# A change to a kernel

A Trainium2 kernel in raw Bass. Each change is traced through the code before it is run; then its result is given, and at the end why.

## The inputs

From the reference program:

~~~python
D_MODEL = 1024
BATCH = 1
SEQ = 1024
DEPTH = 2
MEM_LEN = 256
MIX_W = D_MODEL
GROUP_W = MIX_W // 4
N_FOX_HEADS = 4
N_SB_HEADS = 4
N_MLA_HEADS = 4
N_MEM_HEADS = 4
HEAD_DIM = GROUP_W // 4
MLA_Q_RANK = 256
MLA_KV_RANK = 128
MLA_NOPE = HEAD_DIM
MLA_ROPE = 32
MLA_V = GROUP_W // N_MLA_HEADS
ROPE_THETA = 10000.0
BLOCK_Q = 128
LN_EPS = 1e-5
RMS_EPS = 1e-6
FOX_FORGET_BIAS_INIT = 3.0
DEEPNORM_ALPHA = (2 * DEPTH) ** 0.25
DEEPNORM_BETA = (8 * DEPTH) ** -0.25
SPLIT_SIZES = (GROUP_W, GROUP_W, GROUP_W, N_FOX_HEADS,
               GROUP_W, GROUP_W, GROUP_W,
               MLA_Q_RANK, MLA_KV_RANK, MLA_ROPE,
               GROUP_W,
               MIX_W)
IN_COLS = sum(SPLIT_SIZES)
DEPTH_2 = 1
HEAD_DIM_2 = 64
ATTN_GROUPS = ((128, 1), (512, 4), (2048, 16))
ATTN_HEADS_PER_GROUP = 4
ATTN_HEADS = ATTN_HEADS_PER_GROUP * len(ATTN_GROUPS)
ATTN_WIDTH = ATTN_HEADS * HEAD_DIM_2
ATTN_OUT_WIDTH = ATTN_HEADS_PER_GROUP * HEAD_DIM_2
ATTN_BLOCK = 128
def setup_inputs(seed=0):
    out = dict(first_inputs(seed))
    for name, value in second_inputs(seed + 1).items():
        if name != "x":
            out[name + "_2"] = value
    return out
def setup_inputs(seed=0):
    import zlib
    import numpy as np
    out = dict(_drawn_inputs(seed))
    spreads = {}
    factors = {'mem': 3.482,
     'mem_ln_g': 8.0,
     'mem_ln_b': 8.0,
     'b_forget': 64.0,
     'mla_q_norm_g': 8.0,
     'w_mla_q_up': 3.08,
     'mla_kv_norm_g': 8.0,
     'w_mem_kv': 3.199,
     'norm_mix_post_2': 3.861,
     'norm_ffn_pre_2': 3.501,
     'norm_ffn_post_2': 4.11,
     'iclr_a0_2': 5.992,
     'k_k_2': 2.959,
     'k_a_2': 2.832,
     'gn_w_2': 3.976,
     'gn_b_2': 8.0}
    for name, (base, spread) in spreads.items():
        noise = np.random.default_rng([zlib.crc32(name.encode()), seed]).standard_normal(out[name].shape)
        drawn = base * np.exp(spread * noise) if base else spread * noise
        out[name] = __import__('jax').numpy.asarray(drawn.astype(out[name].dtype))
    for name, factor in factors.items():
        out[name] = (out[name] * factor).astype(out[name].dtype)
    return out
~~~

## The kernel

This version passes the check below. Parts that the changes do not touch are left out, as marked.

~~~python
from contextlib import ExitStack
import numpy as np
import concourse.bass as bass
from concourse import mybir
F32 = mybir.dt.float32
F32R = mybir.dt.float32r
I32 = mybir.dt.int32
ALU = mybir.AluOpType
ACT = mybir.ActivationFunctionType
AX = mybir.AxisListType
P = 128
D = 1024
S = 1024
KT = D // P
NT = S // P
HALF = 512
# ... lines 17 to 29 left out
        self.before = k.stages[-1].sems if k.stages else []
        k.stages.append(self)
    def sem(self, what):
        s = self.scope.enter_context(self.k.nc.semaphore(f"{self.name}_{what}"))
        self.sems.append(s)
        return s
# ... lines 36 to 41 left out
def loop_edge(k, weights=()):
# ... lines 43 to 51 left out
class Kernel:
# ... lines 53 to 57 left out
    def sem(self, name):
        return self.ctx.enter_context(self.nc.semaphore(name))
# ... lines 60 to 63 left out
    def over(self, name, shape, at, dt=F32R):
        return self.nc.alloc_sbuf_tensor_at(name, shape, dt, offset=at)
# ... lines 66 to 69 left out
    def bank(self, b, n=HALF, p0=0, p1=P):
        return self.psum[p0:p1, b, 0:n]
# ... lines 72 to 77 left out
        mm = nc.tensor.matmul(out, lhs, rhs, start=(i == 0), stop=(i == len(pairs) - 1))
# ... lines 79 to 98 left out
class SplitWeights:
    def __init__(self, k, high, two, prefix, sources, slots, ctx, more=None):
        self.more = more or {}
        self.k, self.high, self.two, self.src, self.slots = k, high, two, sources, slots
        self.loaded = [ctx.enter_context(k.nc.semaphore(f"{prefix}_loaded_{c}")) for c in range(len(sources))]
# ... lines 104 to 113 left out
    def split(self, pool, chunks, rounded, done, used=None, first=0):
        nc = self.k.nc
        for n, c in enumerate(chunks):
            w = self.width(c)
            high, value, low = self.high[self.slots[c]][:, :, 0:w], self.value(c), self.two[self.slots[c]][1][:, :, 0:w]
# ... lines 119 to 121 left out
            nc.gpsimd.tensor_copy(high, value).then_inc(rounded, 1)
            pool.wait_ge(rounded, first + n + 1)
            nc.gpsimd.tensor_tensor(low, value, high, ALU.subtract).then_inc(done, 1)
# ... lines 125 to 127 left out
def split_gemm(nc, out, pairs, first=True, last=True):
    n = len(pairs)
    for i, (lhs, rhs) in enumerate(pairs):
        for j, (x, y) in enumerate(((lhs[0], rhs[0]), (lhs[0], rhs[1]), (lhs[1], rhs[0]))):
            mm = nc.tensor.matmul(out, x, y, start=(first and i == 0 and j == 0),
                                  stop=(last and i == n - 1 and j == 2))
    return mm
def split_transpose_stage(k, name, src, high, low, scale=None, shift=None, store=None, prefetch=(), splits=(), w=None):
    value, low = low
    nc = k.nc
    st = Stage(k, name)
# ... lines 139 to 141 left out
    with nc.Block() as block:
# ... lines 143 to 161 left out
        def _(act):
            for g in range(2 * KT):
                c = g // 2
                act.wait_ge(turned, g + 1)
                if scale is None:
                    nc.scalar.copy(place(value, g), k.bank(g % 8)).then_inc(scaled, 1)
# ... lines 168 to 175 left out
        def _(dve):
            for g in range(2 * KT):
                dve.wait_ge(scaled, g + 1)
                nc.vector.tensor_copy(place(high, g), place(value, g)).then_inc(rounded, 1)
                dve.wait_ge(rounded, g + 1)
                nc.vector.tensor_tensor(place(low, g), place(value, g), place(high, g), ALU.subtract).then_inc(split, 1)
# ... lines 182 to 184 left out
class Condition:
    def __init__(self, k, a, number, weights, sums, rows):
        self.k, self.number, self.weights, self.sums = k, number, weights, sums
# ... lines 188 to 194 left out
        part, at = divmod(self.column(j), D)
# ... lines 196 to 198 left out
        part, at = divmod(self.column(j), D)
        if part in POST_PART:
# ... lines 201 to 211 left out
    def load_weights(self, sp, j):
# ... lines 213 to 215 left out
        sp.dma_start(self.weights[j % 2], self.ada[:, :, at:at + 256]).then_inc(self.weights_here[j % 2], 16)
# ... lines 217 to 292 left out
    st = Stage(k, name)
# ... lines 294 to 299 left out
    for g, (c, shape, pairs, who, _) in enumerate(groups):
# ... lines 301 to 396 left out
def transpose_stage(k, name, src, dst, channel_tiles, scale=None, shift=None, prefetch=(), w=None):
    nc = k.nc
    st = Stage(k, name)
# ... lines 400 to 402 left out
    with nc.Block() as block:
# ... lines 404 to 431 left out
        def _(act):
            for g in range(0, n, 2):
# ... lines 434 to 436 left out
                if scale is None:
                    nc.scalar.copy(out, k.bank(g % 8)).then_inc(evac["act"], 1)
# ... lines 439 to 443 left out
    st = Stage(k, name)
# ... lines 445 to 450 left out
    first = [max(0, P * b - HALF * half) for p, half, b in units]
# ... lines 452 to 460 left out
    def part(bufs, u, c0=None, c1=HALF):
        return bufs[u % len(bufs)].rearrange("p (e n) -> p e n", e=2)[:, :, first[u] if c0 is None else c0:c1]
    def total(u):
        p, half, b = units[u]
# ... lines 465 to 603 left out
def pair_attention(k, name, bufs, q, key, value, out, pair_units, diagonal=None, bias=None, bias_here=(),
                   prefetch=(), w=None, splits=(), turned_part=None, late=(), late_weights=None):
    nc = k.nc
    st = Stage(k, name)
# ... lines 608 to 611 left out
    weights, turned_buf = bufs
# ... lines 613 to 616 left out
    before = [sum(pieces[:u]) for u in range(N + 1)]
    first_col = [2 * sum(len(rows) for _, rows in units[:u]) for u in range(N)]
    half = (slice(0, 64), slice(64, P))
    low, total, inverse = k.rowmax, k.negmax, k.inverse_sum
# ... lines 621 to 634 left out
    with nc.Block() as block:
# ... lines 636 to 753 left out
        def _(act):
# ... lines 755 to 763 left out
            def move(u, j):
# ... lines 765 to 769 left out
                nc.scalar.copy(turned_buf[u % 2][:, j * HALF:j * HALF + n], k.bank(4 + c % 2, n)).then_inc(moved, 1)
            for it in range(N + 1):
# ... lines 772 to 777 left out
                if it == 0:
                    for i, (pairs, dst) in enumerate(late):
                        act.wait_ge(late_done, i // 2 * 2 + 2)
                        nc.scalar.copy(dst, late_place(k, i)).then_inc(late_moved, 1)
# ... lines 782 to 785 left out
    half = 16
# ... lines 787 to 810 left out
    k.x_at = k.next_place()
# ... lines 812 to 836 left out
(C_FL, C_FQ, C_FK, C_FV, C_SQ, C_SK, C_SV, C_CQ, C_CKV, C_MQ, C_MK, C_MV, C_GATE, _, _, _, C_OUT, _, _, _) = CHUNKS
# ... lines 838 to 841 left out
def first_block(k, a):
    nc = k.nc
    with ExitStack() as own:
# ... lines 845 to 852 left out
        h_high = k.over("h_high", [P, KT, S], k.ht_at)
# ... lines 854 to 904 left out
def over_columns(b, c, t, col, width, high=None, low=None):
    tok = slice(t * P, (t + 1) * P)
    high, low = (b.h_high, b.h_low) if high is None else (high, low)
# ... lines 908 to 921 left out
def boundary(k, a, last, b):
    nc = k.nc
    st = Stage(k, f"edge_{b.number if b else DEPTH}")
# ... lines 925 to 947 left out
        for half in range(2):
# ... lines 949 to 976 left out
    def bank(g, n=HALF):
        return k.bank(g % 4, n)
# ... lines 979 to 981 left out
        half, c, i = g // 16, g // 4 % 4, g % 4
# ... lines 983 to 994 left out
    with nc.Block() as block:
# ... lines 996 to 1151 left out
        def _(dve):
# ... lines 1153 to 1183 left out
            def low(half, c):
# ... lines 1185 to 1187 left out
                nc.vector.tensor_tensor(b.h_low[:, c, s], k.bank(4 + n % 4), b.h_high[:, c, s], ALU.subtract).then_inc(split, 1)
# ... lines 1189 to 1337 left out
        def _(act):
# ... lines 1339 to 1342 left out
            def high(half, c):
                n = 8 * half + c
                act.wait_ge(turned, n + 1)
                nc.scalar.copy(b.h_high[:, c, half * HALF:(half + 1) * HALF], k.bank(4 + n % 4)).then_inc(rounded, 1)
            def evacuate(n):
                kind = fox[n][0]
                act.wait_ge(products, n_out + n + 1)
                if kind == "logit":
                    half = fox[n][1]
                    nc.scalar.copy(logits[:, half * HALF:(half + 1) * HALF], k.bank((n_out + n) % 4)[0:4, :]).then_inc(act_evac, 1)
                elif kind == "value":
                    nc.scalar.copy(b.values[:, fox[n][1], :], bank(n_out + n, 256)).then_inc(act_evac, 1)
                elif kind == "query":
                    nc.scalar.mul(b.qt[:, fox[n][1], 0:HALF], bank(n_out + n), -HEAD_SCALE).then_inc(act_evac, 1)
                else:
                    nc.scalar.copy(b.kt[:, fox[n][1], 0:HALF], bank(n_out + n)).then_inc(act_evac, 1)
# ... lines 1359 to 1415 left out
            if b:
# ... lines 1417 to 1428 left out
                if mem:
                    act.wait_ge(condition_here, 16)
                    nc.scalar.activation(sigmoid, condition, ACT.Sigmoid).then_inc(silu_ready, 1)
def first_layer(k, a, b):
# ... lines 1433 to 1460 left out
    def condition(n):
        weights = [x.rearrange("p a s -> p (a s)").rearrange("p (kt c) -> p kt c", c=256) for x in (mixed[:, 4:6, :], b.scratch[:, 4:6, :])]
# ... lines 1463 to 1492 left out
    low = kt[:].rearrange("p a s -> p (a s)")[:, 0:NT * RANKS].rearrange("p (t r) -> p t r", t=NT)
# ... lines 1494 to 1529 left out
        for half in range(2):
# ... lines 1531 to 1551 left out
def latent_heads(k, b, tag, arrived, low, low_t, gain, up_q, up_kv, kr, sine, trig, turn):
    nc = k.nc
    qt, kt, values = b.qt, b.kt, b.values
    st = Stage(k, "latent_heads" + tag)
# ... lines 1556 to 1574 left out
    with nc.Block() as block:
# ... lines 1576 to 1617 left out
        def _(act):
# ... lines 1619 to 1631 left out
            for t in range(NT):
                u = len(ups) + t
                act.wait_ge(products, u + 1)
                nc.scalar.copy(values[:, t, :], k.bank(u % 6, 256)).then_inc(moved, 1)
# ... lines 1636 to 1655 left out
def gate_stage(k, b, tag):
    nc, W = k.nc, b.W
    mixed = b.mixed
    st = Stage(k, "gate" + tag)
# ... lines 1660 to 1662 left out
    with nc.Block() as block:
# ... lines 1664 to 1689 left out
        def _(act):
            def round_high(g):
                act.wait_ge(step, g + 1)
                nc.scalar.copy(part_of(b.mixed_high, g), part_of(mixed, g)).then_inc(mixed_rounded, 1)
            for g in range(n_groups):
                act.wait_ge(products, g + 1)
                nc.scalar.activation(part_of(b.gate_sigmoids, g), k.bank(g % 4), ACT.Sigmoid).then_inc(sigmoid, 1)
# ... lines 1697 to 1717 left out
PAIRS = D // P
# ... lines 1719 to 1747 left out
        self.sem, self.eng, self.n = st.sem(name), eng, 0
# ... lines 1749 to 1754 left out
    st = Stage(k, name)
# ... lines 1756 to 1781 left out
def second_block(k, a, out):
    nc = k.nc
    w_in = a["w_in_2"][0].rearrange("(kt p) c -> p kt c", p=P)
    with ExitStack() as own:
# ... lines 1786 to 1795 left out
        with ExitStack() as merged_scope:
# ... lines 1797 to 1807 left out
            gates = Gates(k, w_in, oat_at, wr_at, merged_at)
# ... lines 1809 to 1811 left out
            merged = k.sb("merged_channel_major", [P, KT, S], ctx=merged_scope)
# ... lines 1813 to 1846 left out
def window_attention(k, qk, vt, weights, turned_buf, parts, masks, oat, clear, w_in, early, late):
    nc = k.nc
    st = Stage(k, "window")
# ... lines 1850 to 1860 left out
    before = [sum(pieces[:u]) for u in range(N + 1)]
    low, total, logs = (k.sb(f"window_{n}", [P, N, 2, 4], ctx=k.window_scope) for n in ("row_min", "row_sum", "row_log"))
    inverse = k.sb("window_row_inverse", [P, 2, 4], ctx=k.window_scope)
    half = (slice(0, 64), slice(64, P))
# ... lines 1865 to 1875 left out
    with nc.Block() as block:
# ... lines 1877 to 2025 left out
        def _(act):
# ... lines 2027 to 2038 left out
            def move(u, j):
# ... lines 2040 to 2044 left out
                nc.scalar.copy(turned_buf[u % 2][:, j * HALF:j * HALF + n], k.bank(4 + c % 2, n)).then_inc(moved, 1)
            def lse_move(u):
# ... lines 2047 to 2050 left out
                nc.scalar.copy(to_tokens(lses[p][g], g, run), from_rows(k.bank(7), g)).then_inc(lse_moved, 1)
# ... lines 2052 to 2061 left out
            for it in range(N + 2):
# ... lines 2063 to 2068 left out
                if it == 0:
                    for i, (pairs, dst) in enumerate(late):
                        act.wait_ge(late_done, i // 2 * 2 + 2)
                        nc.scalar.copy(dst, late_place(k, i)).then_inc(late_moved, 1)
# ... lines 2073 to 2091 left out
class PairWeights:
# ... lines 2093 to 2096 left out
        self.low = [k.over(f"pair_weights_low_{i}", [P, KT, P], at + 8 * kb * i) for i in range(2)]
        self.high = [k.over(f"pair_weights_high_{i}", [P, KT, P], at + 8 * kb * i + 4 * kb) for i in range(2)]
# ... lines 2099 to 2104 left out
    def split(self, pool, n):
        s = n % 2
        pool.wait_ge(self.here[s], 16 * (n // 2 + 1))
        self.nc.gpsimd.tensor_copy(self.high[s][:], self.value[s][:]).then_inc(self.rounded, 1)
        pool.wait_ge(self.rounded, n + 1)
        self.nc.gpsimd.tensor_tensor(self.low[s][:], self.value[s][:], self.high[s][:], ALU.subtract).then_inc(self.ready, 1)
# ... lines 2111 to 2118 left out
def window_weights(k, a):
# ... lines 2120 to 2124 left out
    high = [k.over(f"window_weights_high_{i}", shape, at + 16 * kb * i) for i in range(2)]
# ... lines 2126 to 2130 left out
def windows(k, a, w_in, mod, oat, scope):
# ... lines 2132 to 2141 left out
    k.h_high, k.h_low = k.over("h_high_again", [P, KT, S], qk_at), k.over("h_split_low", [P, KT, S], k.ht_at)
# ... lines 2143 to 2151 left out
    low = k.low_rank
    high = k.over("h_split_high", [P, KT, S], k.x_at)
# ... lines 2154 to 2163 left out
    def angles(dve):
        steps = [0]
        def chain(ins):
            steps[0] += 1
            ins.then_inc(trig_step, 1)
            dve.wait_ge(trig_step, steps[0])
# ... lines 2170 to 2189 left out
    st = Stage(k, "window_project")
# ... lines 2191 to 2197 left out
    part = [more[:, i, :] for i in range(2)]
# ... lines 2199 to 2201 left out
    with nc.Block() as block:
        @block.sync
        def _(sp):
# ... lines 2205 to 2209 left out
            sp.dma_start(early.h_home, high[:].bitcast(F32)).then_inc(h_away, 16)
# ... lines 2211 to 2233 left out
        def _(pe):
# ... lines 2235 to 2251 left out
            def project(i):
                c = i // 2
                if i % 2 == 0:
                    pe.wait_ge(w_split, c)
                for half in range(2):
                    g = 2 * i + half
                    room(g)
                    gemm(nc, k.bank(g % 4), [(W.parts(c, j, i % 2 * P, i % 2 * P + P), (token_half(high, j, half), token_half(k.h_low, j, half)))
                                             for j in range(KT)]).then_inc(products, 1)
# ... lines 2261 to 2288 left out
        def _(act):
            for j in range(KT):
                if j % 4 == 0:
                    act.wait_ge(k.x_away[j // 4], 16)
                nc.scalar.copy(high[:, j, :], k.ht[:, j, :]).then_inc(h_rounded, 1)
            for i in range(TILES):
                for half in range(2):
# ... lines 2296 to 2300 left out
                    else:
                        nc.scalar.copy(dst, src).then_inc(moved, 1)
# ... lines 2303 to 2310 left out
            for n in range(WINDOW_GROUPS * NT - LATE_VALUES):
# ... lines 2312 to 2314 left out
                nc.scalar.copy(vt[:, VALUE_ORDER[group], t, :], k.bank(g % 4, 256)).then_inc(moved, 1)
                if n == 3:
                    act.wait_ge(low_shifted, 2 * LOW_TILES)
                    nc.scalar.activation(low[0:64, 0, :], low[0:64, 0, :], ACT.Tanh)
                    nc.scalar.activation(low[:, 1, :], low[:, 1, :], ACT.Sigmoid)
        @block.vector
        def _(dve):
            for j in range(KT):
                dve.wait_ge(h_rounded, j + 1)
                nc.vector.tensor_tensor(k.h_low[:, j, :], k.ht[:, j, :], high[:, j, :], ALU.subtract).then_inc(h_split, 1)
# ... lines 2325 to 2348 left out
    weights, turned = ([k.over(f"window_{what}_{i}", [P, 2048], place + 16 * 1024 * n + 8 * 1024 * i, F32) for i in range(2)]
                       for n, what in enumerate(("softmax", "softmax_turned")))
    parts = [k.x[:, i, :] for i in range(8)] + [more[:, i, :] for i in range(2)]
    late = [([((high[:, j, t * P:(t + 1) * P], k.h_low[:, j, t * P:(t + 1) * P]), W.parts(W_LOW + WINDOW_GROUPS, j, 0, 256)) for j in range(KT)],
             vt[:, VALUE_ORDER[-1], t, :]) for t in range(NT - LATE_VALUES, NT)]
    window_attention(k, qk, vt, weights, turned, parts, masks, oat, [*k.x_away, here, sin_in, cos_in, trig_step, h_away], w_in, k.early, late)
J_ORDER = (1, 0, 2)
EARLY_GROUPS = 2
def rwkv_front_groups():
    def low_rank(p):
        return [(kind, half, p, "act") for half in range(2) for kind in ("low_w", "low_a")]
    k_first, r_first, v_first = J_ORDER
    out = [(k_first, 0, 0, "dve"), (k_first, 1, 0, "dve"), (r_first, 0, 0, "dve")] + low_rank(0)
    out += [(r_first, 1, 0, "dve"), (v_first, 0, 0, "dve"), (v_first, 1, 0, "dve")] + low_rank(1)
    for p in range(1, PAIRS):
        for j in J_ORDER:
            out += [(j, half, p, "dve") for half in range(2)]
        if p + 1 < PAIRS:
            out += low_rank(p + 1)
    return out
def rwkv_front_banks(groups):
    first = {j: 2 + 2 * i for i, j in enumerate(J_ORDER)}
    return [first[kind] + half if p == 0 and kind in first else (kind in J_ORDER and half) or (kind == "low_a") * 1
            for kind, half, p, _ in groups]
def rwkv_back_units():
    out = []
    for it in range(-1, PAIRS + 1):
        back, of_out, front = 0 <= it < PAIRS, it >= 1, it + 1 < PAIRS
# ... lines 2377 to 2386 left out
        if back:
            out += [("t2", it, "act")]
            for lev in range(3, 6):
                out += [(f"turn{lev}", it, "act"), (f"z{lev}", it, "dve"), (f"t{lev}", it, "act")]
# ... lines 2391 to 2413 left out
def rwkv(k, a, w_in, vec, oat, gates, scope):
    nc = k.nc
    low, pairs = k.low_rank, k.early.pairs
# ... lines 2417 to 2446 left out
    k.kept_ort = kept_ort = nc.dram_tensor("rwkv_waiting", (P, PAIRS, S), F32, kind="Internal").ap()
# ... lines 2448 to 2451 left out
    st = Stage(k, "pairs")
    front_done, back_done, state_done = (st.sem(n) for n in ("front_done", "back_done", "state_sums_done"))
# ... lines 2454 to 2459 left out
        st.sem(n) for n in ("kept", "key_ready", "square_ready", "growth_ready", "decay_ready", "key_norm_ready",
                            "state_ready", "y_squares_ready", "y_root_ready"))
    lx_ready, inv_ready, cum_ready, t_ready, bonus_in, k_ready, clamped, key_scaled, a_ready, b_ready, ends_ready = (
# ... lines 2463 to 2468 stand in the diff
    def done_front(*key):
        return front.at[key] + 1 - EARLY_GROUPS
    def wait_front(eng, *key):
        n, bank = front_at(*key)
        if n >= EARLY_GROUPS:
            eng.wait_ge(front_done, n + 1 - EARLY_GROUPS)
# ... lines 2475 to 2482 left out
    def front_freed(eng, *key):
        who, count = front.freed(front.at[key])
        eng.wait_ge(front_free[who], count)
    rows = (slice(0, 64), slice(64, 128))
# ... lines 2487 to 2497 left out
    with nc.Block() as block:
        @block.sync
        def _(sp):
            st.clear_previous(sp)
            def low_weights(p):
                if p >= 2:
                    sp.wait_ge(front_done, done_front("low_a", 1, p - 2))
# ... lines 2505 to 2510 left out
            def tile(n):
                if n >= 3:
                    sp.wait_ge(front_done, done_front(J_ORDER[(n - 2) % 3], 1, (n - 2) // 3))
# ... lines 2514 to 2525 left out
            for it in range(PAIRS):
                f = it + 1
                if f + 1 < PAIRS:
                    low_weights(f + 1)
                if f < PAIRS:
                    tile(3 * f + 2)
                if 1 <= it and it + 2 < PAIRS:
                    gate_weights(it + 2)
                if it >= 1:
                    keep_out(it - 1)
                if f + 1 < PAIRS:
# ... lines 2537 to 2543 stand in the diff
        def _(pe):
            def front_bank(*key):
                n, bank = front_at(*key)
# ... lines 2547 to 2557 left out
            def low_rank(p, half):
                s = slice(half * HALF, (half + 1) * HALF)
                if half == 0:
                    pe.wait_ge(low_here[p % 2], 32 * (p // 2 + 1))
                for r, kind in zip(rows, ("low_w", "low_a")):
                    nc.tensor.matmul(front_bank(kind, half, p), wla[r, p % 2, :], low[r, 0, s],
                                     start=True, stop=True).then_inc(front_done, 1)
            def project(p, first=0):
                for i, j in enumerate(J_ORDER[first:], first):
                    n = 3 * p + i
                    pe.wait_ge(pairs.ready, n + 1)
                    for half in range(2):
                        bank = front_bank(j, half, p)
                        for c, product in enumerate(pairs.products(k, n, half)):
                            mm = split_gemm(nc, bank, [product], first=(c == 0), last=(c == KT - 1))
# ... lines 2573 to 2578 stand in the diff
                    mm = nc.tensor.matmul(k.bank(b + half), k.head_ones, src[:, half * HALF:(half + 1) * HALF], start=True, stop=True)
                mm.then_inc(back_done, 1)
            def turned(key, p, src):
                b = back_bank(key, p)
# ... lines 2583 to 2646 left out
            def pair(p, fill):
# ... lines 2648 to 2651 left out
                if p == 0:
                    front_freed(pe, 2, 1, 0)
                wide("lb0", p, 0, cut(kk), both, True, False)
                if p + 1 < PAIRS:
# ... lines 2656 to 2660 left out
                fill(2)
# ... lines 2662 to 2664 left out
                front_freed(pe, 2, 1, p)
# ... lines 2666 to 2669 left out
                fill(2)
                pe.wait_ge(inv_ready, p + 1)
                for lev in range(1, 6):
                    if lev > 1:
                        wait_freed(pe, f"t{lev - 1}", p)
                    turned(f"turn{lev}", p, inv)
                    if lev == 1:
                        pe.wait_ge(lx_ready, p + 1)
                    crossed(f"z{lev}", p, slot(lbx, 0), cut_at(inv), False)
                    if lev == 1:
# ... lines 2680 to 2682 left out
                    if lev == 2 and p:
                        variance(p - 1)
                    fill(2)
                    wait_freed(pe, f"turn{lev}", p)
                    wait_freed(pe, f"z{lev}", p)
                    if lev < 5:
                        crossed(f"t{lev}", p, cut(inv_t), cut(z), True)
                    else:
                        straight("t5", p, cut(z), cut(inv_t))
                    fill(2)
# ... lines 2693 to 2696 left out
                for i in range(2):
                    wide(f"wu{i}", p, i, cut(inv), lambda r, n, h: aw[r, n, :, :].rearrange("p q c -> p (q c)"), True, False)
                    fill(1)
                wait_freed(pe, "b_tok", p)
                for i in range(2):
                    wait_freed(pe, f"wu{i}", p)
                    wide(f"gr{i}", p, i, slot(wu, 0), slot(lbx, 1, 3), False, True)
                    fill(1)
# ... lines 2705 to 2718 left out
                fill(1)
                pe.wait_ge(state_done, 15 * p + 1)
                pe.wait_ge(y_begun, p + 1)
                for n in range(1, NCH):
# ... lines 2723 to 2726 left out
                    if n == NCH - 1:
                        mm.then_inc(back_done, 1)
                    fill(1)
# ... lines 2730 to 2742 stand in the diff
                    low_rank(0, 0)
                    low_rank(0, 1)
                    fill(KT)
                    key_norm(0)
                    fill(2 * KT + 1)
# ... lines 2748 to 2751 left out
                if it + 1 < PAIRS:
                    bonus_sum(it + 1)
                if it + 2 < PAIRS:
                    low_rank(it + 2, 0)
        @block.vector
        def _(dve):
# ... lines 2758 to 2763 left out
            def level(p, lev):
                b = wait_back(dve, f"z{lev}", p)
                mask = k.level[lev].unsqueeze(1).unsqueeze(1).broadcast_to([P, 2, 8, CHUNK])
                nc.vector.tensor_tensor(side(z[:] if lev else inv[:]), side_of(b), mask, ALU.mult).then_inc(back_free["dve"], 1)
            def add_identity(x, p, done):
                nc.vector.tensor_tensor(x, x, k.eye64.unsqueeze(1).broadcast_to([P, NCH, CHUNK]), ALU.add).then_inc(done, 1)
            def shift(x, j, half, p):
                bank = wait_front(dve, j, half, p)
                mu, at = col(j, p), half * HALF
                dve.wait_ge(kept, 6 * p + 2 * J_ORDER.index(j) + half + 1)
# ... lines 2774 to 2792 left out
            def logs(p):
                front_freed(dve, "low_w", 1, p)
                for n in range(NCH):
                    s = slice(n * CHUNK, (n + 1) * CHUNK)
                    last = nc.vector.tensor_tensor_scan(cum[:, s], one, sw[:, s], 0.0, ALU.mult, ALU.add)
                last.then_inc(cum_ready, 1)
            def iclr_term(p):
                front_freed(dve, "low_a", 1, p)
# ... lines 2801 to 2832 left out
            for it in range(-1, PAIRS + 1):
                p, o, f = it, it - 1, it + 1
                is_back, is_out, is_front = 0 <= it < PAIRS, it >= 1, f < PAIRS
# ... lines 2836 to 2872 left out
                if is_back:
# ... lines 2874 to 2876 left out
                    for i in range(2):
                        b = wait_back(dve, f"gr{i}", p)
                        part = slice(8 * i, 8 * i + 8)
# ... lines 2880 to 2884 left out
                if is_front:
# ... lines 2886 to 2889 left out
                    front_freed(dve, 0, 1, f)
# ... lines 2891 to 2894 left out
                    front_freed(dve, 2, 1, f)
                    bonus_of(f)
        @block.gpsimd
        def _(pool):
            def decayed_r(f):
                pool.wait_ge(shrunk, f + 1)
                front_freed(pool, 0, 1, f)
# ... lines 2902 to 2904 left out
            def split(n):
                if n >= 3:
                    pool.wait_ge(front_done, done_front(J_ORDER[(n - 2) % 3], 1, (n - 2) // 3))
# ... lines 2908 to 2911 left out
            split(4)
            for f in range(1, PAIRS):
                split(3 * f + 2)
                decayed_r(f)
# ... lines 2916 to 2921 stand in the diff
        def _(act):
            step = Chain(st, act, "act_step")
            def move(key, p, dst, src=None):
                b = wait_back(act, key, p)
                nc.scalar.copy(dst, k.banks2(b) if src is None else src(b)).then_inc(back_free["act"], 1)
# ... lines 2927 to 2930 left out
            def sigmoid(kind, half, p, dst, j):
                bank = wait_front(act, kind, half, p)
                nc.scalar.activation(dst[:, half * HALF:(half + 1) * HALF], bank, ACT.Sigmoid, bias=col(j, p)).then_inc(front_free["act"], 1)
# ... lines 2934 to 2936 left out
            def key_square(p):
                front_freed(act, 1, 1, p)
                nc.scalar.activation(sq, kx, ACT.Square, scale=col(5, p)).then_inc(square_ready, 1)
            def key_scale(p):
                nc.scalar.mul(kk, kx, col(5, p)).then_inc(key_ready, 1)
            def decay(p):
                act.wait_ge(cum_ready, p + 1)
# ... lines 2944 to 2949 stand in the diff
                    act.wait_ge(r_ready, p)
                for half in range(2):
                    sigmoid("low_w", half, p, sw, 3)
                    sigmoid("low_a", half, p, sa, 4)
# ... lines 2954 to 2964 left out
            for it in range(-1, PAIRS + 1):
                p, o, f = it, it - 1, it + 1
                is_back, is_out, is_front = 0 <= it < PAIRS, it >= 1, f < PAIRS
# ... lines 2968 to 2977 left out
                if is_back:
                    for lev in range(1, 6):
                        move(f"turn{lev}", p, inv_t[:])
                        if lev == 1:
                            move("lkv", p, by_side(aw[:, :, 1, :]), side_of)
                        if lev == 2 and is_front:
                            keep_part(kx, 1, 0, f)
                        if lev == 2 and is_out:
                            y_log(o)
                        if lev == 3 and is_front:
                            decay(f)
                        if lev == 4 and is_front:
                            keep_part(kx, 1, 1, f)
                        if lev == 5 and is_front:
                            key_square(f)
                        if lev < 5:
                            move(f"t{lev}", p, side(inv[:]), side_of)
                        else:
                            move("t5", p, inv[:])
                        if lev == 2 and is_out:
                            y_root_of(o)
                        if lev == 3 and is_front:
# ... lines 3000 to 3005 stand in the diff
                    if is_front:
                        keep_part(rx, 0, 0, f)
                    act.wait_ge(ends_ready, p + 1)
# ... lines 3009 to 3021 left out
                    nc.scalar.copy(side(ya), side_of(b)).then_inc(back_free["act"], 2)
                    if is_front:
                        keep_part(vx, 2, 1, f)
                elif is_front:
# ... lines 3026 to 3037 left out
                    keep_part(vx, 2, 1, f)
                elif is_out:
                    y_log(o)
# ... lines 3041 to 3046 stand in the diff
        values, highs = (wr_at, beyond + 32 * kb), (wr_at + 8 * kb, beyond)
        self.k, self.w_in = k, w_in
        self.value = [k.over(f"gates_value_{i}", [P, KT, 2, P], at, F32) for i, at in enumerate(values)]
        self.low = [k.over(f"gates_low_{i}", [P, KT, 2, P], at) for i, at in enumerate(values)]
        self.high = [k.over(f"gates_high_{i}", [P, KT, 2, P], at) for i, at in enumerate(highs)]
        slots = [beyond + (8 + 9 * i) * kb for i in range(2)]
        self.branch = [k.over(f"branch_weights_{i}", [P, 10, P], at, F32) for i, at in enumerate(slots)]
        self.branch_low = [k.over(f"branch_weights_low_{i}", [P, KT, P], at + kb) for i, at in enumerate(slots)]
        self.branch_high = [k.over(f"branch_weights_high_{i}", [P, KT, P], at + 5 * kb) for i, at in enumerate(slots)]
        places = (values[0], highs[0], values[1], oat_at)
        self.out = [k.over(f"mix_out_weights_{i}", [P, KT // 2, HALF], at, F32) for i, at in enumerate(places)]
        self.here = [k.sem(f"gate_weights_here_{i}") for i in range(2)]
        self.out_here = [k.sem(f"mix_out_weights_here_{i}") for i in range(4)]
        self.rounded, self.split_done = k.sem("gate_weights_rounded"), k.sem("gate_weights_split")
# ... lines 3061 to 3063 left out
    def split(self, pool, c):
        nc, s = self.k.nc, c % 2
        pool.wait_ge(self.here[s], 32 * (c // 2 + 1))
        nc.gpsimd.tensor_copy(self.high[s][:], self.value[s][:]).then_inc(self.rounded, 1)
        pool.wait_ge(self.rounded, c + 1)
        nc.gpsimd.tensor_tensor(self.low[s][:], self.value[s][:], self.high[s][:], ALU.subtract).then_inc(self.split_done, 1)
# ... lines 3070 to 3076 left out
        n, part = divmod(i, 2)
        sp.dma_start(self.out[i][:], w_out[:, 4 * part:4 * part + 4, n * HALF:(n + 1) * HALF]).then_inc(self.out_here[i], 16)
def branches(k, a, post, post_at, oat, merged, gates, w_out):
    nc = k.nc
    wbr = a["w_branch_2"][0].rearrange("(kt p) c -> p kt c", p=P)
    st = Stage(k, "branches")
    names = ("attention_done", "branches_done", "gates_done", "sigmoids_ready", "joined", "added", "attention_back", "rows_here",
             "branch_rounded", "branch_split", "rwkv_rounded", "rwkv_split")
    (attention_done, branches_done, gates_done, sigmoids_ready, joined, added, attention_back, rows_here,
     branch_rounded, branch_split, rwkv_rounded, rwkv_split) = (st.sem(n) for n in names)
    rwkv_back = [st.sem(f"rwkv_back_{i}") for i in range(4)]
# ... lines 3088 to 3094 stand in the diff
        return x[:, i, half * HALF:(half + 1) * HALF]
    def done_with(c):
        return max(m for m, (chunk, _) in enumerate(units) if chunk == c) + 1
    with nc.Block() as block:
        @block.sync
        def _(sp):
# ... lines 3101 to 3104 left out
            def load_branch(c):
                sp.dma_start(gates.branch[c % 2][:], wbr[:, :, c * P:(c + 1) * P]).then_inc(branch_here[c % 2], 16)
# ... lines 3107 to 3111 left out
            gates.load(sp, 1)
            load_branch(0)
            load_branch(1)
            for i in range(3):
                sp.wait_ge(k.ort_away[i], 16 * len(range(i, PAIRS, 3)))
            for q in range(4):
# ... lines 3118 to 3128 stand in the diff
                load_piece(q)
            gates.load_out(sp, w_out, 2)
            sp.wait_ge(rwkv_split, len(pieces))
            for i in range(2):
# ... lines 3133 to 3138 left out
            gates.load_out(sp, w_out, 3)
            sp.wait_ge(branches_done, 2 * KT)
            sp.dma_start(k.x_two[:], k.x_home).then_inc(k.x_back, 16)
            sp.wait_ge(rows_here, 32)
        @block.tensor
        def _(pe):
            def gate(n):
# ... lines 3146 to 3152 stand in the diff
                                                             (part(k.h_high, j, half), part(k.h_low, j, half)))
                                                            for j in range(KT)])
                mm.then_inc(gates_done, 1)
            def room(m):
                if m < 4:
                    pe.wait_ge(sigmoids_ready, GATES - 3 + m)
                else:
                    pe.wait_ge(joined, m - 3)
            def of_attention(m):
# ... lines 3162 to 3165 left out
                gemm(nc, k.bank(2 * (m % 4)), [(gates.branch[c % 2][:, j, :], part(oat, j, half)) for j in range(2)]).then_inc(attention_done, 1)
            def of_rwkv(m):
                c, half = units[m]
                pe.wait_ge(branch_split, c + 1)
                pe.wait_ge(rwkv_split, KT * (half + 1))
# ... lines 3171 to 3177 stand in the diff
                of_attention(m)
                of_rwkv(m)
            for m in range(2 * LAST, 2 * KT):
                room(m)
                of_attention(m)
            for m in range(2 * LAST, 2 * KT):
                of_rwkv(m)
        @block.gpsimd
        def _(pool):
            def branch(c):
                pool.wait_ge(branch_here[c % 2], 16 * (c // 2 + 1))
                if c >= 2:
# ... lines 3190 to 3197 stand in the diff
            for c in range(2, KT):
                branch(c)
        @block.scalar
# ... lines 3201 to 3214 stand in the diff
            for n in range(GATES - 1):
                sigmoids(n)
            for q in range(KT):
                round_piece(q)
            sigmoids(GATES - 1)
# ... lines 3220 to 3222 left out
        def _(dve):
            for q, (half, j) in enumerate(pieces):
                dve.wait_ge(rwkv_rounded, q + 1)
                nc.vector.tensor_tensor(part(k.h_low, j, half), waiting[:, q % 4, :], part(k.h_high, j, half), ALU.subtract).then_inc(rwkv_split, 1)
                if q == KT - 1:
                    dve.wait_ge(sigmoids_ready, GATES)
            for m, (c, half) in enumerate(units):
                dve.wait_ge(attention_done, m + 1)
                dve.wait_ge(branches_done, m + 1)
                nc.vector.tensor_tensor(part(merged, c, half), part(merged, c, half), k.bank(2 * (m % 4)), ALU.mult)
                r = part(of_rwkv_sig, c, half)
                nc.vector.tensor_tensor(r, r, k.bank(2 * (m % 4) + 1), ALU.mult).then_inc(joined, 1)
                dve.wait_ge(joined, m + 1)
                nc.vector.tensor_tensor(part(merged, c, half), part(merged, c, half), r, ALU.add).then_inc(added, 1)
UP_ORDER = [(0, 0), (1, 0), (0, 1), (1, 1)] + [(tile, half) for tile in range(2, KT) for half in range(2)]
class FeedForward:
    def __init__(self, k, a, oat_at, ort_at, wr_at, merged_at):
        self.k, kb = k, 1024
        beyond = merged_at + 32 * kb
        self.h_high = k.over("ffn_in_high", [P, KT, S], k.ht_at)
        self.h_low = k.over("ffn_in_low", [P, KT, S], k.x_at)
        self.x = k.over("x_again", [P, NT, D], k.x_at, F32)
        self.hid_high = k.over("hidden_high", [P, KT, S], merged_at)
        self.w_high = [k.over(f"ffn_weights_high_{i}", [P, 4 * HALF], at) for i, at in enumerate((oat_at, wr_at))]
        places = (beyond, wr_at + 8 * kb)
        self.w_value = [k.over(f"ffn_weights_value_{i}", [P, 4 * HALF], at, F32) for i, at in enumerate(places)]
        self.w_low = [k.over(f"ffn_weights_low_{i}", [P, 4 * HALF], at) for i, at in enumerate(places)]
        self.hid_value = k.over("hidden_value", [P, KT, S], beyond + 8 * kb, F32)
        self.hid_low = k.over("hidden_low", [P, KT, S], beyond + 8 * kb)
# ... lines 3252 to 3263 left out
    def weights(self, c, i, c0, c1):
        w = 256 if c < 4 else HALF
        return [part[:, i * w + c0:i * w + c1] for part in (self.w_high[c % 2], self.w_low[c % 2])]
    def up_product(self, g, i):
        tile, half = UP_ORDER[g]
        s = slice(half * HALF, (half + 1) * HALF)
        return self.weights(tile // 2, i, tile % 2 * P, tile % 2 * P + P), (self.h_high[:, i, s], self.h_low[:, i, s])
    def begin_up(self, g):
        split_gemm(self.k.nc, self.k.bank(g), [self.up_product(g, i) for i in range(KT - 1)], last=False)
    def split_chunk(self, pool, c, rounded, split, count):
        nc = self.k.nc
        high, value, low = self.w_high[c % 2], self.w_value[c % 2], self.w_low[c % 2]
        nc.gpsimd.tensor_copy(high[:], value[:]).then_inc(rounded, 1)
        pool.wait_ge(rounded, count)
        nc.gpsimd.tensor_tensor(low[:], value[:], high[:], ALU.subtract).then_inc(split, 1)
def mix_out(k, ffn, merged, gates, mod, post):
    nc = k.nc
    st = Stage(k, "mix_out")
# ... lines 3282 to 3292 left out
    with nc.Block() as block:
        @block.sync
        def _(sp):
            st.clear_previous(sp)
            ffn.load(sp, 0, 0)
            for half in range(2):
                sp.wait_ge(x_ready, 4 * half + 4)
                tiles = slice(4 * half, 4 * half + 4)
# ... lines 3301 to 3303 left out
        def _(pe):
            def project(t):
                tok = slice(t * P, (t + 1) * P)
                if t >= 2:
                    pe.wait_ge(y_scaled, t - 1)
                for n in range(2):
                    if t == 0:
                        pe.wait_ge(gates.out_here[2 * n], 16)
                        pe.wait_ge(gates.out_here[2 * n + 1], 16)
                    mm = gemm(nc, k.bank(2 * (t % 2) + n), [(merged[:, i, tok], gates.out[2 * n + i // 4][:, i % 4, :]) for i in range(KT)])
                mm.then_inc(products, 1)
# ... lines 3315 to 3324 left out
            for t in range(NT):
                project(t)
# ... lines 3327 to 3343 left out
        def _(act):
# ... lines 3345 to 3356 left out
            def high(half, c):
# ... lines 3358 to 3405 left out
    ffn.sems_before = [k.x_back, ffn.loaded[0]] + gates.here + gates.out_here + [gates.rounded, gates.split_done]
def feed_forward(k, ffn, post, out):
# ... lines 3408 to 3410 left out
    h_high, h_low, hid_high, hid_value, hid_low = ffn.h_high, ffn.h_low, ffn.hid_high, ffn.hid_value, ffn.hid_low
    w_high, loaded, weights, back = ffn.w_high, ffn.loaded, ffn.weights, ffn.back
    def ffn_part(part, which):
        first, last = which == "first", which == "last"
        st = Stage(k, f"ffn_part_{part}")
# ... lines 3416 to 3431 left out
        with nc.Block() as block:
# ... lines 3433 to 3462 left out
            def _(pe):
                for g in range(2 * KT):
# ... lines 3465 to 3469 left out
                    split_gemm(nc, k.bank(g % 4), [ffn.up_product(g, i) for i in range(begun, KT)], first=not begun).then_inc(up_done, 1)
# ... lines 3471 to 3535 left out
            def _(act):
                def round_high(g):
                    act.wait_ge(squared, g + 1)
                    nc.scalar.copy(place(hid_high, g), place(hid_value, g)).then_inc(rounded, 1)
# ... lines 3540 to 3561 left out
    for part in range(1, PARTS - 1):
# ... lines 3563 to 3585 left out
~~~

## The check

Each version is built for the chip and then run in the instruction-level simulator with its race detector on. The run must end, and the outputs must be finite and agree with the reference within bounds. A version can fail by a data race, a semaphore race, a deadlock, NaN or inf, wrong values, a read of memory that it has not written, or a refusal by the build. The simulator fills memory that was never written with NaN and refuses most reads of bytes that still belong to an earlier tile.

## Change 1, to the kernel above

~~~diff
--- before.py
+++ after.py
@@ -2463,6 +2463,7 @@
         st.sem(n) for n in ("l_and_identity_ready", "first_inverse_ready", "logs_ready", "iclr_term_ready", "bonus_products_ready", "k_ready", "clamped",
                             "key_scaled", "a_ready", "b_ready", "ends_ready"))
     r_ready, y_begun, keeps_ready = st.sem("r_ready"), st.sem("y_sums_begun"), st.sem("keeps_ready")
+    early_gates, early_moved = st.sem("early_gates_done"), st.sem("early_gates_moved")
     def front_at(*key):
         n = front.at[key]
         return n, k.bank(front_banks[n])
@@ -2537,7 +2538,7 @@
                     tile(3 * f + 3)
                     tile(3 * f + 4)
                 elif f < PAIRS:
-                    sp.wait_ge(front_done, done_front(J_ORDER[2], 1, PAIRS - 1))
+                    sp.wait_ge(front_done, done_front(J_ORDER[1], 1, PAIRS - 1))
                     gates.load(sp, 0)
             keep_out(PAIRS - 1)
         @block.tensor
@@ -2573,6 +2574,22 @@
                             if c == KT - 1:
                                 mm.then_inc(front_done, 1)
                             yield
+            def first_gates():
+                for _ in range(GATES_AFTER):
+                    yield
+                pe.wait_ge(gates.split_done, 1)
+                for g, (i, half) in enumerate(EARLY_GATES):
+                    if g < 2:
+                        front_freed(pe, J_ORDER[2], half, PAIRS - 1)
+                    else:
+                        pe.wait_ge(early_moved, g - 1)
+                    t = slice(half * HALF, (half + 1) * HALF)
+                    for c in range(KT):
+                        weights = gates.high[0][:, c, i, :], gates.low[0][:, c, i, :]
+                        mm = split_gemm(nc, k.bank(half), [(weights, (k.h_high[:, c, t], k.h_low[:, c, t]))], first=(c == 0), last=(c == KT - 1))
+                        if c == KT - 1:
+                            mm.then_inc(early_gates, 1)
+                        yield
             def by_head_ones(key, p, src):
                 b = back_bank(key, p)
                 for half in range(2):
@@ -2730,13 +2747,13 @@
                     if n == 4 and p + 1 < PAIRS:
                         key_norm(p + 1)
             for it in range(-1, PAIRS + 1):
-                steps = project(it + 1) if 0 <= it < PAIRS - 1 else iter(())
+                steps = project(it + 1) if 0 <= it < PAIRS - 1 else first_gates() if it == PAIRS - 1 else iter(())
                 def fill(n):
                     for _ in range(n):
                         next(steps, None)
                 if 0 <= it < PAIRS:
                     pair(it, fill)
-                    fill(3 * 2 * KT)
+                    fill(GATES_AFTER + 3 * 2 * KT)
                 elif it < 0:
                     steps = project(0, 1)
                     fill(KT)
@@ -2916,6 +2933,7 @@
                 if f + 1 < PAIRS:
                     split(3 * f + 3)
                     split(3 * f + 4)
+            pool.wait_ge(front_done, done_front(J_ORDER[2], 1, PAIRS - 1))
             gates.split(pool, 0)
             pool.wait_ge(gates.split_done, 1)
         @block.scalar
@@ -2944,6 +2962,10 @@
                 nc.scalar.activation(sw, cum, ACT.Exp, scale=-E_HALF).then_inc(shrunk, 1)
             def growth(p):
                 nc.scalar.activation(cum, cum, ACT.Exp, scale=E_HALF).then_inc(grown, 1)
+            def early_gate(g):
+                half = EARLY_GATES[g][1]
+                act.wait_ge(early_gates, g + 1)
+                nc.scalar.copy(k.x[:, 0, half * HALF:(half + 1) * HALF], k.bank(half)).then_inc(early_moved, 1)
             def low_sigmoids(p):
                 if p:
                     act.wait_ge(b_ready, p)
@@ -3000,6 +3022,8 @@
                             growth(f)
                         if lev == 5 and is_front:
                             key_scale(f)
+                        if p == PAIRS - 1 and lev in (3, 5):
+                            early_gate(lev // 2 - 1)
                     if is_out:
                         wait_freed(act, "gate", o)
                     move("wu0", p, wu[:, 0:8, :, :].rearrange("p (m i) q c -> p i m (q c)", i=2), side_rows)
@@ -3041,6 +3065,8 @@
                     y_root_of(o)
                 if f + 1 < PAIRS:
                     low_sigmoids(f + 1)
+EARLY_GATES = [(1, 0), (1, 1), (0, 0), (0, 1)]
+GATES_AFTER = 8
 class Gates:
     def __init__(self, k, w_in, oat_at, wr_at, merged_at):
         kb, beyond = 1024, merged_at + 32 * 1024
@@ -3088,7 +3114,7 @@
     branch_here = [st.sem(f"branch_weights_here_{i}") for i in range(2)]
     of_attention_sig, of_rwkv_sig = merged, k.over("rwkv_gate_sigmoids", [P, KT, S], k.x_at, F32)
     waiting = k.over("rwkv_out_arrived", [P, 4, HALF], post_at, F32)
-    GATES, LAST = 2 * KT, KT - 1
+    GATES, LAST, EARLY = 2 * KT, KT - 1, 2
     units = [(0, 0), (1, 0), (0, 1), (1, 1)] + [(c, half) for c in range(2, KT) for half in range(2)]
     pieces = [(half, j) for half in range(2) for j in range(KT)]
     def part(x, i, half):
@@ -3118,11 +3144,12 @@
                 load_piece(q)
             sp.dma_start(oat[:], k.kept_oat).then_inc(attention_back, 16)
             for c in range(2, KT):
-                sp.wait_ge(gates_done, 2 * (c - 2) + 2)
+                if c > 2:
+                    sp.wait_ge(gates_done, 2 * (c - 2) + 2 - EARLY)
                 gates.load(sp, c)
             for s in k.ort_away:
                 sp.sem_clear(s)
-            sp.wait_ge(gates_done, 2 * LAST)
+            sp.wait_ge(gates_done, 2 * LAST - EARLY)
             gates.load_out(sp, w_out, 0)
             gates.load_out(sp, w_out, 1)
             for q in range(4, len(pieces)):
@@ -3146,7 +3173,9 @@
                 c, half = divmod(n, 2)
                 if half == 0:
                     pe.wait_ge(gates.split_done, c + 1)
-                if n >= 4:
+                if n == 4:
+                    pe.wait_ge(sigmoids_ready, EARLY)
+                elif n >= 6:
                     pe.wait_ge(sigmoids_ready, n - 3)
                 for i in range(2):
                     mm = gemm(nc, k.bank(2 * (n % 4) + i), [((gates.high[c % 2][:, j, i, :], gates.low[c % 2][:, j, i, :]),
@@ -3171,7 +3200,7 @@
                 gemm(nc, k.bank(2 * (m % 4) + 1), [((gates.branch_high[c % 2][:, j, :], gates.branch_low[c % 2][:, j, :]),
                                                     (part(k.h_high, j, half), part(k.h_low, j, half)))
                                                    for j in range(KT)]).then_inc(branches_done, 1)
-            for n in range(GATES):
+            for n in range(EARLY, GATES):
                 gate(n)
             for m in range(2 * LAST):
                 room(m)
@@ -3190,8 +3219,8 @@
                     pool.wait_ge(branches_done, done_with(c - 2))
                 gates.split_branch(pool, c, branch_rounded, branch_split)
             for c in range(1, KT):
-                if c >= 2:
-                    pool.wait_ge(gates_done, 2 * (c - 2) + 2)
+                if c > 2:
+                    pool.wait_ge(gates_done, 2 * (c - 2) + 2 - EARLY)
                 gates.split(pool, c)
                 if c in (2, 3):
                     branch(c - 2)
@@ -3201,14 +3230,19 @@
         def _(act):
             def sigmoids(n):
                 c, half = divmod(n, 2)
-                act.wait_ge(gates_done, n + 1)
+                if n < EARLY:
+                    waiting_gate = part(of_rwkv_sig, c, half)
+                    nc.scalar.activation(waiting_gate, waiting_gate, ACT.Sigmoid)
+                    nc.scalar.activation(part(of_attention_sig, c, half), k.bank(half), ACT.Sigmoid).then_inc(sigmoids_ready, 1)
+                    return
+                act.wait_ge(gates_done, n + 1 - EARLY)
                 for i, sig in enumerate((of_attention_sig, of_rwkv_sig)):
                     ins = nc.scalar.activation(part(sig, c, half), k.bank(2 * (n % 4) + i), ACT.Sigmoid)
                 ins.then_inc(sigmoids_ready, 1)
             def round_piece(q):
                 half, j = pieces[q]
                 act.wait_ge(rwkv_back[q % 4], 16 * (q // 4 + 1))
-                act.wait_ge(gates_done, GATES - 1 + half)
+                act.wait_ge(gates_done, GATES - 1 + half - EARLY)
                 nc.scalar.copy(part(k.h_high, j, half), waiting[:, q % 4, :]).then_inc(rwkv_rounded, 1)
             for i in range(3):
                 act.wait_ge(k.ort_away[i], 16 * len(range(i, PAIRS, 3)))
~~~

### Trace

1. The hunks in order.
 - `early_gates`, `early_moved`: two stage semaphores.
 - SP: `gates.load(sp, 0)` now waits for `J_ORDER[1]` of pair 7 instead of `J_ORDER[2]`.
 - PE: generator `first_gates`, 8 empty steps, then four groups into banks 0 and 1.
 - PE loop: the generator runs at `it == 7`; the closing fill grows to 56.
 - Pool: a new `front_done` wait before `gates.split(pool, 0)`.
 - ACT: `early_gate` copies bank 0 or 1 to `k.x[:, 0, ...]` at levels 3 and 5 of pair 7.
 - Constants `EARLY_GATES`, `GATES_AFTER`, `EARLY = 2`.
 - `branches`: `gates_done` counts drop by 2, gates 0 and 1 are skipped, `sigmoids(0)` and `sigmoids(1)` take banks 0/1 and the `k.x` bytes.

2. Does the earlier load overwrite live pair weights? Pair 7 has tiles 21, 22, 23 in slots 1, 0, 1. A pair slot is 8 KiB (`at + 8 * kb * i`, high at +4 KiB). Gate value 0 takes [P,8,2,128] F32 = 8 KiB at `wr_at`, and high 0 the next 8 KiB. The `PairWeights` base is left out; with it at `wr_at`, value 0 covers slot 0, free once tile 22 is done, which is `J_ORDER[1]`. High 0 covers slot 1, free once tile 23 is done, which is the new Pool wait on `J_ORDER[2]`. The two waits fit that layout exactly. Tile 23 is the last one loaded, so nothing refills slot 0.

3. Can the weights arrive in time without a cycle? SP issues the load at `it = 6`, after `keep_out(5)`. Pool reaches `gates.split` after `decayed_r(7)`, whose `shrunk` value comes from `decay(7)` at level 3 of pair 6. Nothing printed there needs PE work of `it = 7`. PE's `pe.wait_ge(gates.split_done, 1)` is therefore met without PE advancing.

4. PE and ACT stepping for pair 7. Calls to `next` number 1 to 8 are empty. The two printed `fill(2)` before the levels give 4, level 1 brings 8, level 2 brings 12, level 3 brings 16, level 4 brings 20, level 5 brings 24. Group 0 is calls 9 to 16, ending right after `t3` is issued. ACT at level 3 moves `t3` and then runs `early_gate(3 // 2 - 1)` = 0, waiting for `early_gates` 1. PE issues that group before it waits for the freed `t3`, so no cycle arises. Group 1 is calls 17 to 24, after `t5`; ACT at level 5 runs `early_gate(1)` after moving `t5`. Unseen extra fills could only make the groups earlier.

5. Groups 2 and 3 reuse banks 0 and 1. They wait `early_moved` 1 and 2, the increments of the copies out of those same banks. The remaining fills plus `fill(GATES_AFTER + 3 * 2 * KT)` exhaust the generator: 40 calls are needed. For earlier pairs 56 calls on a 48-step generator are harmless because of `next(steps, None)`.

6. Are banks 0 and 1 otherwise free? `rwkv_front_banks` gives `half` for J groups of p > 0, 0 for `low_w`, 1 for `low_a`. The last groups are (2,0,7) and (2,1,7), and groups 0 and 1 wait with `front_freed(pe, J_ORDER[2], half, PAIRS - 1)`. No `low_rank(8)` exists. The DVE shift waits `kept` before it frees, which covers the ACT read too. The back bank map is left out; the pair-0 fronts in banks 2 to 7 are consistent with back work living there. Each group opens with `first=(c == 0)`; the Trainium skill's PSUM page says that clears bits over that bank only, so groups interleaved in other banks are not disturbed.

7. Operands. Group (i, half) uses `gates.high[0][:, c, i, :]` against `k.h_high`, `k.h_low`, the same product as `gate(n)` with c = 0. i = 1 is the rwkv gate and goes to `k.x`; i = 0 stays in the bank and goes to `of_attention_sig`. No swap. ACT reading PSUM and writing SBUF is legal.

8. Do the bytes at the destination agree? `of_rwkv_sig` is [P, KT, S] F32 at `k.x_at`, so chunk 0, half h is `[:, 0, 512h:512h+512]`. `k.x[:, 0, ...]` is sliced with the same numbers, and the FFN's `x_again` at `k.x_at` is [P, NT, D], the same shape in bytes. The in-place sigmoid then reads written data.

9. Is `k.x[:, 0, :]` idle during pair 7 of the rwkv stage? The windows used `k.x` for `parts` and `h_split_high`, in an earlier stage. The rwkv buffer placement stands in left-out lines (2417 to 2446). ACT in `branches` waits on `k.ort_away` before any sigmoid, which shows that outgoing rows overlap either `merged` or `of_rwkv_sig`; if they were in slot 0 of `k.x`, the new copy would race with pair 6's output. The printed text does not say which. `merged` is a scoped allocation and a plausible overlap. This stays open, a residual risk of type B.

10. Cross-stage order: groups 2 and 3 raise `early_gates` to 3 and 4 with no waiter, and `sigmoids(0)` reads the bank with no wait. The Block end must order it: `mix_out` likewise has PE reading `merged` after the last `added` increments, with no printed wait on that semaphore. Both new semaphores are in `st.sems`, so the next stage's clear takes them.

11. `branches` counts. Gates 2 to 15 give `gates_done` 14. Gate 2 uses banks 4,5; gate 3 banks 6,7; gate 4 banks 0,1 after `sigmoids_ready` 2; gate 5 banks 2,3, unused so far; gate 6 banks 4,5 after 3, meaning sigmoids(2). Correct. ACT waits n - 1 for gate n: the (n - 1)th. `round_piece` waits 13 for half 0 (gate 14 is the 13th) and 14 for half 1. `gates.load` c = 2 needs no wait, since chunk 0 was read in the earlier stage; c = 3 waits 2, gates 2 and 3. `load_out` waits 12, gates through 13, chunk 6. `room(0)` still waits 13 `sigmoids_ready`; all 16 sigmoids increment, so it holds. A leftover wait on 15 or 16 in left-out lines would hang; every printed one is adjusted.

12. Weighing: bank handover, weight slots, generator timing and shifted counts all close. The riskiest new access is the ACT copy into `k.x[:, 0, ...]` during pair 7. Its later read closes by matching offsets, but its freedom from rwkv scratch rests on left-out placement. The forecast is a pass, with a data race on those bytes as the first alternative.

Verdict before the run: it passes the check (chance of passing: 69 in 100).

### Result

The version read memory that it had not written, or went out of bounds.

~~~text
RuntimeError: Attempt to read data for sbuf tensor rwkv_gate_sigmoids_28940 (id: 119) accessed memory that's potentially conflicting with
  - x_residual (line 61, 
~~~

## Trying a fix

The message refuses a read through `rwkv_gate_sigmoids`, the tensor allocated in `branches` at `k.x_at`, because the bytes conflict with `x_residual`. Line 61 is given for `x_residual`; the message is cut there, so other owners may follow. `x_residual` is likely the name behind `k.x`, whose allocation is left out. The change made `early_gate` copy groups 0 and 1 to `k.x[:, 0, ...]`, and the new `sigmoids(0)` and `sigmoids(1)` read those bytes through `of_rwkv_sig` before anything was written under that name. Before the change the first access through it was a write. Equal offsets do not make one tensor of two. A repair has to write and read both halves through one tensor. Allocating it in `rwkv` serves both, without mixing names inside chunk 0. The other carried gate stays in `k.bank(half)`, under one name already.

~~~diff
--- before.py
+++ after.py
@@ -2465,4 +2465,5 @@
     r_ready, y_begun, keeps_ready = st.sem("r_ready"), st.sem("y_sums_begun"), st.sem("keeps_ready")
     early_gates, early_moved = st.sem("early_gates_done"), st.sem("early_gates_moved")
+    k.gate_sigmoids = k.over("rwkv_gate_sigmoids", [P, KT, S], k.x_at, F32)
     def front_at(*key):
         n = front.at[key]
@@ -2966,5 +2967,5 @@
                 half = EARLY_GATES[g][1]
                 act.wait_ge(early_gates, g + 1)
-                nc.scalar.copy(k.x[:, 0, half * HALF:(half + 1) * HALF], k.bank(half)).then_inc(early_moved, 1)
+                nc.scalar.copy(k.gate_sigmoids[:, 0, half * HALF:(half + 1) * HALF], k.bank(half)).then_inc(early_moved, 1)
             def low_sigmoids(p):
                 if p:
@@ -3113,5 +3114,5 @@
     rwkv_back = [st.sem(f"rwkv_back_{i}") for i in range(4)]
     branch_here = [st.sem(f"branch_weights_here_{i}") for i in range(2)]
-    of_attention_sig, of_rwkv_sig = merged, k.over("rwkv_gate_sigmoids", [P, KT, S], k.x_at, F32)
+    of_attention_sig, of_rwkv_sig = merged, k.gate_sigmoids
     waiting = k.over("rwkv_out_arrived", [P, 4, HALF], post_at, F32)
     GATES, LAST, EARLY = 2 * KT, KT - 1, 2
~~~

The copy and the later sigmoid now name the same tensor, shape and bytes, so the read finds its own data. No byte is added, and no count or wait changes. The remaining risks are a left-out use of chunk 0 of `k.x_at` during pair 7, and the order across the Block end for groups 2 and 3, whose last increments have no waiter. The refused read may have hidden either. A pass is the more likely outcome. Chance of passing: 80 in 100.

The patched version passed the check.

The run confirms that sharing one tensor ends the refusal and that the check finds no second fault; it was not run on a chip. The bytes, copies and waits look the same as before, so the patch quiets an ownership check and gives up nothing. That they are the same bytes rests on the placement of `k.x`, which is left out.

## Why change 1 failed

The rule is the check's own: it "refuses most reads of bytes that still belong to an earlier tile". In the passing kernel ACT wrote each part from PSUM before the vector engine read it, which made the alias safe. The address and dtype of `k.x` are not printed; if they match `k.x_at` and `F32`, the stored bytes would be the same and only the checker objects. No chip run is shown.

The trace in hindsight. Step 8 went wrong. It found the offsets equal and concluded that "The in-place sigmoid then reads written data." It compared addresses only. Asking under which name the bytes were written, with the check's stated refusal in mind, would have shown the failure.

Step 12 repeated it: the later read "closes by matching offsets".

Step 9's possible race on `k.x[:, 0, :]` was not reported. The patched version still writes the same slice, at `k.x_at`, at the same point, and it passed.

Of step 11's counts, the wait at c = 3 is 2 * (3 - 2) + 2 - 2 = 2, so it stands, as do 14, 12, and 13 and 14 for `round_piece`.

To carry over. When tensors placed by offset share SBUF bytes, check that each read goes through the tensor under which those bytes were last written, not merely one at the same offset, since this simulator tracks which tensor owns the bytes. A change that moves a first write into an earlier stage can break this.
